# Hybrid attention layer: dilated and top-k latent heads, gating, residual, normalisation

A Trainium2 kernel in raw Bass, and a series of changes to it. Each change is traced through the code, then its result is given.

The kernel turns tiles of `x` on TensorE, splits activations and weights into a high and a low part, and projects them in seven column chunks with three matmuls per product. ScalarE makes the high parts, evacuates PSUM and runs the exponentials; VectorE makes the low parts, the masks and the top-k work; GpSimd does the weight low parts and the rotary steps. Attention then runs over `UNITS`, 16 heads by 8 row tiles, with the transposes of `p` three units and the value products four units behind the scores. Every turn through a shared PSUM bank is listed once in `USES`; its index fixes the `s_tr` count that announces it and, through `freed` and `rounded`, the counts of `s_fa`, `s_fv` and `s_hi`. All ordering between engines and DMA queues comes from such semaphore counts, so each engine must walk the uses in the same order.

## The inputs

The reference program's inputs, by name, type and shape:

~~~text
x: float32 [1, 1024, 1024]
positions: int32 [1, 1024]
norm_in_gain: float32 [1, 1024]
w_in: float32 [1, 1024, 3524]
kv_norm_gain: float32 [1, 128]
w_uk: float32 [1, 128, 64]
w_uv: float32 [1, 8, 128, 64]
idx_k_norm_gain: float32 [1, 64]
branch_norm_gain_a: float32 [1, 512]
branch_norm_gain_b: float32 [1, 512]
w_out: float32 [1, 1024, 1024]
final_norm_gain: float32 [1024]
~~~

## The kernel

This version passes the check below. Parts that the changes do not touch are left out, as marked.

~~~python
import math
import numpy as np
import concourse.bass as bass
from concourse import mybir
from contextlib import ExitStack
F32 = mybir.dt.float32
F32R = mybir.dt.float32r
BF16 = mybir.dt.bfloat16
I32 = mybir.dt.int32
U8 = mybir.dt.uint8
ALU = mybir.AluOpType
ACT = mybir.ActivationFunctionType
P = 128
SEQ = 1024
D = 1024
HD = 64
HA = HB = 8
WIDTH = HA * HD
ROT, HALF = HD // 4, HD // 8
IH = 4
LAT = 128
TOPK = min(256, SEQ // 4)
EPS = 1e-6
THETA = 500000.0
PATTERNS = ((128, 1), (512, 4), (2048, 16))
SPLITS = (WIDTH, WIDTH, WIDTH, WIDTH, WIDTH, LAT, WIDTH, IH * HD, HD, IH)
OFF = [0]
# ... lines 28 to 30 left out
T = SEQ // P
KT = D // P
SCALE = HD ** -0.5
BIG = 1e30
FILL = -3e38
IDXW = IH * HD + HD + IH + LAT
CH_IDX, CH_QA, CH_KA, CH_VA, CH_QB, CH_ZA, CH_ZB, CH_OUT0, CH_OUT1 = range(9)
NIN = 7
CHUNK_COL = {CH_QA: QA0, CH_KA: KA0, CH_VA: VA0, CH_QB: QB0, CH_ZA: ZA0, CH_ZB: ZB0}
CHUNK_W = [IDXW] + [512] * 8
CI_IQ, CI_IK, CI_IW, CI_CKV = 0, IH * HD, IH * HD + HD, IH * HD + HD + IH
NSTAGE = 3
SPILL = 4
SEL = range(TOPK // P, T)
NSEL = len(SEL)
SOFF = {}
# ... lines 47 to 50 left out
STOT = _o
IDX_GROUPS = [(t, k0, min(512, (t + 1) * P - k0)) for t in SEL for k0 in range(0, (t + 1) * P, 512)]
TORD = (7, 0, 6, 1, 5, 2, 4, 3)
HEADS = HA + HB
UNITS = [(head, t) for head in range(HEADS) for t in TORD]
NU = len(UNITS)
TIE_PARTS = 6
TIE_AT = {3 + 5 * n // 3: n for n in range(TIE_PARTS * NSEL)}
LAG_T, LAG_V = 3, 4
SM_SLOTS, PT_SLOTS = 4, 3
PT_PARTS = [[(b, min(4, t + 1 - b)) for b in range(0, t + 1, 4)] for _, t in UNITS]
def prep_names(head):
    return [("q", head, g) for g in range(2)] + [("k", head, g) for g in range(2) if head < HA]
def side_uses(i):
    if i >= NU:
        return []
    head, j = divmod(i, T)
    names = []
    if head == 0 and j < 2:
        names.append(("kbt", j))
    if head + 1 < HEADS and 2 <= j < 2 + len(prep_names(head + 1)):
        names.append(prep_names(head + 1)[j - 2])
    if head >= HA and j == 6:
        names.append(("ya", head - HA))
    return names
def late_uses(i):
    return [("vb", n) for n in range(3 * i, min(3 * i + 3, T))]
IDX_STEPS = {(CH_QA, 1, 3): [("ckv", 0)], (CH_QA, 1, 4): [("ckv", 1)],
             (CH_QA, 1, 5): [("ik", 0), ("ik", 1)], (CH_QA, 1, 6): [("iq", SEL[0])]}
for _i, (_t, _k0, _w) in enumerate(IDX_GROUPS):
    for _h in range(IH):
        _at = (CH_QA * 4 + 1) * KT + 7 + (IH * _i + _h) // 2
        _names = IDX_STEPS.setdefault((_at // (4 * KT), _at // KT % 4, _at % KT), [])
        if _h == 0 and _k0 == 0 and _t + 1 in SEL:
            _names.append(("iq", _t + 1))
        _names.append(("score", _i, _h))
IDX_STEPS[CH_VA, 0, 3] = [("kb",)]
X_STEPS = {(p, k): 2 * p + 2 + n for p in range(T // 2 - 1) for n, k in enumerate((1, 4) if p else (3, 6))}
IDX_TILES = ((0, T - 4), (T - 4, T - 2), (T - 2, T))
def transpose_uses():
    uses = [(("rows",), "V")]
    for t in range(T):
        uses += [(("x", t, g), "V") for g in range(2)]
        if t == 1:
            uses.append((("gains",), "V"))
    for key in sorted(IDX_STEPS):
        uses += [(n, "A" if n[0] in ("ckv", "kb") else "V") for n in IDX_STEPS[key] if n[0] != "score"]
    uses += [(n, "V") for n in prep_names(0)]
    for i in range(NU + LAG_T):
        uses += [(n, "V") for n in side_uses(i)] + [(n, "A") for n in late_uses(i)]
        if i >= LAG_T:
            u = i - LAG_T
            uses += [(("p", u, n), "A" if part == (0, 4) else "V") for n, part in enumerate(PT_PARTS[u])]
    uses += [(("yb", t), "V") for t in range(T)]
    return uses
USES = transpose_uses()
USE_AT = {name: n for n, (name, _) in enumerate(USES)}
def bank_ring():
    banks, before, last = [], [], {}
# ... lines 110 to 117 left out
USE_BANK, USE_BEFORE = bank_ring()
def freed(n):
    return sum(e == "A" for _, e in USES[:n + 1]), sum(e == "V" for _, e in USES[:n + 1])
def rounded(n):
    return sum(e == "V" and name[0] not in ("p", "rows", "gains") for name, e in USES[:n + 1])
def hybrid_layer(nc, x, positions, norm_in_gain, w_in, kv_norm_gain, w_uk, w_uv, idx_k_norm_gain,
# ... lines 124 to 127 left out
    K = 1024
    def at(name, shape, dt, offset):
        size = int(np.prod(shape[1:])) * mybir.dt.size(dt)
        assert base + offset + size <= limit, (name, base + offset + size, limit)
        return nc.alloc_sbuf_tensor_at(name, shape, dt, offset=base + offset)
    cursor = [0]
    def sb(name, shape, dt=F32):
        o = cursor[0]
        cursor[0] += (int(np.prod(shape[1:])) * mybir.dt.size(dt) + 31) // 32 * 32
        return at(name, shape, dt, o)
    def sem(name):
        return ctx.enter_context(nc.semaphore(name))
    with ctx:
# ... lines 141 to 179 left out
        R = o + (32 + 2 * NSTAGE) * K
# ... lines 181 to 189 left out
        Q = R + 64 * K
# ... lines 191 to 194 left out
        S = Q + 32 * K
# ... lines 196 to 205 left out
        V = S + 21 * K
# ... lines 207 to 213 left out
        W = V + 24 * K
# ... lines 215 to 241 left out
        psum = ctx.enter_context(nc.psum_tensor("psum", [P, 8, 512], F32))
        PROJ_BANKS = ((0, 7), (4, 5))
        OBANK = (0, 7)
        OUT_BANKS = ((4, 5), (2, 3), (0, 7))
        q_dram = nc.dram_tensor("qb_spill", [T, P, WIDTH], F32, kind="Internal").ap()
        z_dram = [nc.dram_tensor(f"z{b}_spill", [T, P, WIDTH], F32, kind="Internal").ap() for b in range(2)]
# ... lines 248 to 316 left out
        def tbank(name, lanes=slice(0, P)):
            return psum[lanes, USE_BANK[USE_AT[name]], :]
# ... lines 319 to 325 left out
        def w_split(c):
            return (whi1, wlo1) if c == CH_OUT1 else (whi, wlo)
        def proj_bank(c, t):
            return psum[:, PROJ_BANKS[((c * T + t) // 2) % 2][t % 2], 0:CHUNK_W[c]]
        @block.sync
        def _(sp):
# ... lines 332 to 344 left out
            def x_load(t):
                sp.dma_start(xraw[:, t, :], x[0, t * P:(t + 1) * P, :]).then_inc(s_x[t], 16)
            sp.dma_start(ginr[:, :], norm_in_gain.rearrange("o (t p) -> (o t) p", p=P)).then_inc(s_rows, 16)
            sp.dma_start(posr[:, :], positions.rearrange("o (t p) -> (o t) p", p=P)).then_inc(s_rows, 16)
            for k in range(KT):
# ... lines 350 to 359 left out
            sp.dma_start(uk[:, :], w_uk[0]).then_inc(s_small, 16)
            sp.dma_start(uv[:, :, :], w_uv[0].rearrange("h c d -> c h d")).then_inc(s_small, 16)
            def store_spill(c, t):
                n = (c - CH_QB) * T + t
# ... lines 364 to 379 left out
            for n in range(SPILL):
                sp.wait_ge(s_spill[n], 16 * 3 * T // SPILL)
            sp.wait_ge(s_tr, USE_AT[("k", HA - 1, 1)] + 1)
            sp.dma_start(qb[:, :, :], q_dram.rearrange("t p n -> p t n")).then_inc(s_qb, 16)
            def load_za(t):
                if t >= 2:
                    sp.wait_ge(s_ya, t - 1)
                sp.dma_start(za_in[:, t % 2, :], z_dram[0][t]).then_inc(s_za[t % 2], 16)
            def load_zb(m):
                if m >= 2:
                    sp.wait_ge(s_yb, m - 1)
                sp.dma_start(zb_in[:, m % 2, :, :], z_dram[1][:, :, m * HD:(m + 1) * HD]
                             .rearrange("t p d -> p t d")).then_inc(s_zb[m % 2], 16)
# ... lines 393 to 398 left out
            def load_residual(c, n):
                sp.dma_start(hres[c][:, 2 * n:2 * n + 2, :], xt[:, 2 * n:2 * n + 2, c * 512:(c + 1) * 512])\
                    .then_inc(s_xr[c][n], 16)
            sp.dma_start(fgain[:, :], final_norm_gain.unsqueeze(0).to_broadcast([P, D])).then_inc(s_gend, 16)
            sp.wait_ge(s_tr, USE_AT[("ya", T - 1)] + 1)
            sp.wait_ge(s_yss, T)
            for n in range(T // 2):
                load_residual(1, n)
            sp.wait_ge(s_mk, NU)
            for n in range(T // 2):
                load_residual(0, n)
# ... lines 410 to 418 left out
        def _(pool):
# ... lines 420 to 435 left out
            g.iota(dist[:, :], pattern=[[-1, SEQ]], base=(T - 1) * P, channel_multiplier=1).then_inc(s_const, 1)
            def w_low(n):
                c, k = divmod(n, KT)
                pool.wait_ge(s_whi, n + 1)
                raw, hi = w_landing(n)[0], w_split(c)[0][:, k, 0:CHUNK_W[c]].bitcast(F32)
                g.tensor_tensor(w_split(c)[1][:, k, 0:CHUNK_W[c]], raw, hi, ALU.subtract).then_inc(s_wsplit, 1)
            def lows(c):
                for k in range(KT):
                    w_low(c * KT + k)
            def rstd(dst, src):
                return g.tensor_tensor(dst, src, neg_half[:, 0:src.shape[1]], ALU.pow)
            steps = [0]
            def rope(v, t, heads, done):
                shape = [P, heads, ROT]
                c = cosd[:, t, :, :].rearrange("p a b -> p (a b)").unsqueeze(1).to_broadcast(shape)
                s = sind[:, t, :, :].rearrange("p a b -> p (a b)").unsqueeze(1).to_broadcast(shape)
                g.tensor_tensor(ropeA[:, 0:heads, :], v[:, :, 0:ROT], c, ALU.mult).then_inc(s_ropei, 1)
                g.tensor_tensor(ropeB[:, 0:heads, :], v[:, :, 0:ROT], s, ALU.mult).then_inc(s_ropei, 1)
                pool.wait_ge(s_ropei, steps[0] + 2)
                g.tensor_tensor(v[:, :, 0:HALF], ropeA[:, 0:heads, 0:HALF], ropeB[:, 0:heads, HALF:ROT],
                                ALU.subtract).then_inc(s_ropei, 1)
                g.tensor_tensor(v[:, :, HALF:ROT], ropeA[:, 0:heads, HALF:ROT], ropeB[:, 0:heads, 0:HALF],
                                ALU.add).then_inc(done[0], 1)
                steps[0] += 3
                done[1] += 1
                pool.wait_ge(s_ropei, steps[0])
                pool.wait_ge(done[0], done[1])
# ... lines 463 to 466 left out
            def double(head):
                if head == 1:
                    for n in range(SPILL):
                        pool.wait_ge(s_spill[n], 16 * 3 * T // SPILL)
                if head >= 2:
                    pool.wait_ge(s_tr, USE_AT[("k", head - 2, 1)] + 1)
                src = ka[:, :, head * HD:(head + 1) * HD].unsqueeze(2).to_broadcast([P, T, 2, HD])
                g.tensor_copy(kdup[:, head % 2] if head else kdup0[:, :, :, :], src).then_inc(s_kd, 1)
            roped, roped_i, roped_kb = [s_rope, 0], [s_roi, 0], [s_kbr, 0]
            def rope_tile(c, t):
                pool.wait_ge(s_pev, c * T + t + 1)
                v = {CH_QA: qa[:, t, :], CH_KA: ka[:, t, :], CH_QB: spill[:, t % SPILL, :]}[c]
                rope(v.rearrange("p (h d) -> p h d", d=HD), t, HA, roped)
            pool.wait_ge(s_sin, 4)
            def idx_rstd(n):
                pool.wait_ge(s_mi, n + 1)
                g.tensor_tensor(*(m[:, :].rearrange("p (j t) -> p j t", t=T)[:, :, slice(*IDX_TILES[n])]
                                  for m in (rs_i, ms_i, neg_half)), ALU.pow).then_inc(s_ri, 1)
            def idx_rope(t0, t1):
                for t in range(t0, t1):
                    pool.wait_ge(s_ni, t + 1)
                    rope(proji[:, t, 0:CI_IW].rearrange("p (h d) -> p h d", d=HD), t, IH + 1, roped_i)
            idx_rstd(0)
            for k in range(NSTAGE):
                w_low(CH_QA * KT + k)
            idx_rstd(1)
            idx_rope(0, 2)
            for k in range(NSTAGE, KT):
                w_low(CH_QA * KT + k)
            idx_rope(2, IDX_TILES[1][1])
            idx_rstd(2)
            idx_rope(IDX_TILES[1][1], T)
            for c in range(CH_QA, NIN):
                turned = c in (CH_QA, CH_KA, CH_QB)
                for t in range(6 if turned else 0):
                    rope_tile(c, t)
                for k in range(KT):
                    w_low((c + 1) * KT + k)
                    if c == CH_QA and k == KT - 1:
                        for t in SEL:
                            last = max(i for i, grp in enumerate(IDX_GROUPS) if grp[0] == t)
# ... lines 508 to 513 left out
                if c == CH_VA:
                    pool.wait_ge(s_fa, freed(USE_AT[("kb",)])[0])
                    for t in range(T):
                        rope(kb[:, t, :, :], t, 2, roped_kb)
# ... lines 518 to 538 left out
        def _(act):
            a = nc.scalar
            def w_high(n):
                c, k = divmod(n, KT)
                raw, landed, count = w_landing(n)
                act.wait_ge(landed, count)
                gain = (ginT if c < NIN else gyT)[:, k:k + 1]
                a.activation(raw, raw, ACT.Copy, scale=gain).then_inc(s_wg, 1)
                act.wait_ge(s_wg, n + 1)
                if c == CH_OUT1:
                    act.wait_ge(s_pv, NU)
                elif c:
                    if k < KT - 1:
                        act.wait_ge(s_wused, (c - 1) * (KT - 1) + k + 1)
                    else:
                        act.wait_ge(s_proj, c * T)
                a.activation(w_split(c)[0][:, k, 0:CHUNK_W[c]], raw, ACT.Copy).then_inc(s_whi, 1)
            def part_high(name, dst):
                act.wait_ge(s_tr, USE_AT[name] + 1)
                a.activation(dst, tbank(name, slice(0, dst.shape[0])), ACT.Copy).then_inc(s_hi, 1)
            def bank_copy(name, dst):
                act.wait_ge(s_tr, USE_AT[name] + 1)
                a.activation(dst, tbank(name)[:, 0:dst.free_size()], ACT.Copy).then_inc(s_fa, 1)
            def squares(t):
                if t >= 2:
                    act.wait_ge(s_ss, t - 1)
                a.activation(xsq[:, t % 2, :], xraw[:, t, :], ACT.Square, accum_out=ms[:, t:t + 1])\
                    .then_inc(s_ss, 1)
            def x_high(t):
                for gg in range(2):
                    part_high(("x", t, gg), uhi[:, 4 * gg:4 * gg + 4, t * P:(t + 1) * P])
            act.wait_ge(s_fv, freed(USE_AT[("rows",)])[1])
            for t in range(2):
                w_high(2 * t)
                x_high(t)
                w_high(2 * t + 1)
            for k in range(4, KT):
                w_high(k)
            squares(0)
            squares(1)
            act.wait_ge(s_ang, 1)
            for j in range(2):
                a.activation(sind[:, :, j, :], ang[:, :, :], ACT.Sin).then_inc(s_sin, 1)
                a.activation(cosd[:, :, j, :], ang2[:, :, :], ACT.Sin).then_inc(s_sin, 1)
            def evac(c, t):
                act.wait_ge(s_proj, c * T + t + 1)
                fn, n = ACT.Copy, (c - CH_QB) * T + t
                if c == CH_IDX:
                    act.wait_ge(s_rs, t + 1)
                    dst = proji[:, t, :]
                elif c in (CH_QA, CH_KA):
                    dst = (qa if c == CH_QA else ka)[:, t, :]
                elif c == CH_VA:
                    act.wait_ge(s_isum, IH * len(IDX_GROUPS))
                    dst = va[:, t, :]
                else:
                    if n >= SPILL:
                        act.wait_ge(s_spill[n % SPILL], 16 * (n // SPILL))
                    dst = spill[:, n % SPILL, :]
                    fn = ACT.Copy if c == CH_QB else ACT.Silu
                a.activation(dst, proj_bank(c, t), fn, scale=rs[:, t:t + 1]).then_inc(s_pev, 1)
            def idx_step(name):
                if name[0] == "ckv":
                    bank_copy(name, ckvT[:, name[1] * 512:(name[1] + 1) * 512])
                elif name[0] == "kb":
                    act.wait_ge(s_tr, USE_AT[name] + 1)
                    src = tbank(name).rearrange("p (t d) -> p t d", d=HD).unsqueeze(2).to_broadcast([P, T, 2, HD])
                    a.activation(kb[:, :, :, :], src, ACT.Copy).then_inc(s_fa, 1)
                elif name[0] == "ik":
                    part_high(name, ikhi[:, name[1] * 512:(name[1] + 1) * 512])
                elif name[0] == "iq":
                    t = name[1]
                    if t - 2 in SEL:
                        last = max(i for i, grp in enumerate(IDX_GROUPS) if grp[0] == t - 2)
                        act.wait_ge(s_isc, IH * (last + 1))
                    part_high(name, iqst[0:HD, t % 2, :])
                else:
                    n, w = IH * name[1] + name[2], IDX_GROUPS[name[1]][2]
                    act.wait_ge(s_isc, n + 1)
                    if n >= 4:
                        act.wait_ge(s_isum, n - 3)
                    a.activation(relu[:, n % 4, 0:w], psum[:, 2 + n % 2, 0:w], ACT.Relu).then_inc(s_rel, 1)
            for c in range(NIN):
                for p in range(4):
                    for k in range(KT):
                        if k == (KT - 2 if p == 3 and c > CH_QA else KT - 1):
                            evac(c, 2 * p)
                            evac(c, 2 * p + 1)
                        if c == 0 and (p, k) in X_STEPS:
                            x_high(X_STEPS[p, k])
                            squares(X_STEPS[p, k])
                        if p == 3 and (c + 1) * KT + k < CH_OUT0 * KT + KT - 2:
                            w_high((c + 1) * KT + k)
                        for name in IDX_STEPS.get((c, p, k), ()):
                            idx_step(name)
            def side(name):
                kind, head = name[0], name[1]
                if kind == "kbt":
                    part_high(name, kbhi[:, head * 512:(head + 1) * 512])
                    return
                if kind == "ya":
                    part_high(name, yhi[0][:, :, head * P:(head + 1) * P])
                    return
                cols = slice(name[2] * 512, (name[2] + 1) * 512)
                if head >= 2:
                    act.wait_ge(s_sc, T * (head - 1))
                part_high(name, qst[0:HD, head % 2, cols] if kind == "q" else khi[:, head % 2, cols])
            def y_squares(b, t):
                n = b * T + t
                if b == 0:
                    act.wait_ge(s_ya, t + 1)
                if n >= 2:
                    act.wait_ge(s_yss, n - 1)
                a.activation(ysq[:, n % 2, :], (qa if b == 0 else qb)[:, t, :], ACT.Square,
                             accum_out=ms_y[:, n:n + 1]).then_inc(s_yss, 1)
            for name in prep_names(0):
                side(name)
            w_high(CH_OUT0 * KT + KT - 2)
            w_high(CH_OUT0 * KT + KT - 1)
            for i in range(NU + LAG_T):
                for name in side_uses(i):
                    side(name)
                if i >= LAG_T:
                    u = i - LAG_T
                    for n, (b, nb) in enumerate(PT_PARTS[u]):
                        if USES[USE_AT[("p", u, n)]][1] == "A":
                            if u >= PT_SLOTS:
                                act.wait_ge(s_pv, u - PT_SLOTS + 1)
                            bank_copy(("p", u, n), pt[:, u % PT_SLOTS, b * P:(b + nb) * P])
                if i < NU:
                    head, t = UNITS[i]
                    act.wait_ge(s_mk, i + 1)
                    v = sm[:, i % SM_SLOTS, 0:(t + 1) * P]
                    a.activation(v, v, ACT.Exp, bias=shift[:, i:i + 1], scale=-1.0,
                                 accum_out=denom[:, head, t:t + 1]).then_inc(s_ex, 1)
                    if head >= HA and i % T == T - 1:
                        y_squares(0, head - HA)
                for name in late_uses(i):
                    bank_copy(name, vb[:, name[1], :])
            def yb_high(t):
                part_high(("yb", t), yhi[1][:, :, t * P:(t + 1) * P])
            yb_high(0)
            yb_high(1)
            act.wait_ge(s_yb, HB)
            for t in range(T):
                if t >= 2:
                    yb_high(t)
                y_squares(1, t)
                w_high(CH_OUT1 * KT + t)
            for n in range(2 * T):
                c, t = divmod(n, T)
                act.wait_ge(s_h, n + 1)
                if n >= 2:
                    act.wait_ge(s_hs, n - 1)
                a.activation(ysq[:, n % 2, :], hres[c][:, t, :], ACT.Square, accum_out=ms_o[:, n:n + 1])\
                    .then_inc(s_hs, 1)
        @block.tensor
        def _(pe):
            te = nc.tensor
            def bank_free(name):
                before = USE_BEFORE[USE_AT[name]]
                if before is not None:
                    by_act, by_dve = freed(before)
                    if by_act:
                        pe.wait_ge(s_fa, by_act)
                    if by_dve:
                        pe.wait_ge(s_fv, by_dve)
            def turn(name, tiles):
                bank_free(name)
                b = tbank(name)
                for j, v in enumerate(tiles):
                    ins = te.matmul(b[0:v.shape[1], j * P:(j + 1) * P], v, ident[:, :], start=True, stop=True,
                                    is_transpose=True)
                ins.then_inc(s_tr, 1)
            def both(v):
                return v.rearrange("p a d -> p (a d)")
            def x_turn(t):
                pe.wait_ge(s_x[t], 16)
                for gg in range(2):
                    turn(("x", t, gg), [xraw[:, t, (4 * gg + j) * P:(4 * gg + j + 1) * P] for j in range(4)])
            def gains_turn():
                pe.wait_ge(s_gains, 32)
                bank_free(("gains",))
                te.matmul(tbank(("gains",))[:, 0:KT], gyr[:, :], ident[0:T, 0:T], start=True, stop=True,
                          is_transpose=True).then_inc(s_tr, 1)
            def pair(c, p, src_ready):
                q = c * 4 + p
                if q >= 2:
                    pe.wait_ge(s_pev, 2 * (q - 1))
                w = CHUNK_W[c]
                for k in range(KT):
                    if p == 0:
                        pe.wait_ge(s_wsplit, c * KT + k + 1)
                    for t in (2 * p, 2 * p + 1):
                        dst, cols = proj_bank(c, t), slice(t * P, (t + 1) * P)
                        if k == 0:
                            src_ready(t)
                        te.matmul(dst, uhi[:, k, cols], whi[:, k, 0:w], start=(k == 0), stop=False)
                        te.matmul(dst, uhi[:, k, cols], wlo[:, k, 0:w], start=False, stop=False)
                        ins = te.matmul(dst, ulo[:, k, cols], whi[:, k, 0:w], start=False, stop=(k == KT - 1))
                        if k == KT - 1:
                            ins.then_inc(s_proj, 1)
                        elif p == 3 and t == T - 1:
                            ins.then_inc(s_wused, 1)
                    if c == 0 and (p, k) in X_STEPS:
                        if (p, k) == min(X_STEPS):
                            gains_turn()
                        x_turn(X_STEPS[p, k])
                    for name in IDX_STEPS.get((c, p, k), ()):
                        idx_step(name)
            def idx_step(name):
                if name[0] == "ckv":
                    pe.wait_ge(s_ni, 4 * (name[1] + 1))
                    turn(name, [proji[:, 4 * name[1] + j, CI_CKV:IDXW] for j in range(4)])
                elif name[0] == "kb":
                    bank_free(name)
                    pe.wait_ge(s_fa, freed(USE_AT[("ckv", 1)])[0])
                    for t in range(T):
                        ins = te.matmul(tbank(name)[:, t * HD:(t + 1) * HD], ckvT[:, t * P:(t + 1) * P], uk[:, :],
                                        start=True, stop=True)
                    ins.then_inc(s_tr, 1)
                elif name[0] == "ik":
                    pe.wait_ge(s_ikd, 1)
                    turn(name, [both(ikdup[:, 4 * name[1] + j]) for j in range(4)])
                elif name[0] == "iq":
                    pe.wait_ge(s_roi, name[1] + 1)
                    turn(name, [proji[:, name[1], h * HD:(h + 1) * HD] for h in range(IH)])
                else:
                    _, i, h = name
                    t, k0, w = IDX_GROUPS[i]
                    n = IH * i + h
                    if k0 == 0 and h == 0:
                        pe.wait_ge(s_fv, freed(USE_AT[("iq", t)])[1])
                    if n >= 2:
                        pe.wait_ge(s_rel, n - 1)
                    dst, q = psum[:, 2 + n % 2, 0:w], iqst[:, t % 2, h * P:(h + 1) * P]
                    te.matmul(dst, q, ikhi[:, k0:k0 + w], start=True, stop=False)
                    te.matmul(dst, q, iklo[:, k0:k0 + w], start=False, stop=True).then_inc(s_isc, 1)
            pe.wait_ge(s_const, 3 + HALF + 3 + 1)
            pe.wait_ge(s_posf, 1)
            for n, v in enumerate((ginr, posf)):
                ins = te.matmul(tbank(("rows",))[:, n * T:(n + 1) * T], v[:, :], ident[0:T, 0:T], start=True,
                                stop=True, is_transpose=True)
            ins.then_inc(s_tr, 1)
            x_turn(0)
            x_turn(1)
            for c in range(NIN):
                for p in range(4):
                    pair(c, p, lambda t: pe.wait_ge(s_fv, freed(USE_AT[("x", t, 1)])[1]) if c == 0 else None)
            def b_values(name):
                bank_free(name)
                te.matmul(tbank(name), ckvT[:, name[1] * P:(name[1] + 1) * P],
                          uv[:, :, :].rearrange("p h d -> p (h d)"), start=True, stop=True).then_inc(s_tr, 1)
            def side(name):
                kind, head = name[0], name[1]
                if kind == "ya":
                    pe.wait_ge(s_ya, head + 1)
                    turn(name, [qa[:, head, j * P:(j + 1) * P] for j in range(4)])
                elif kind == "kbt":
                    pe.wait_ge(s_kbr, 4 * (head + 1))
                    turn(name, [both(kb[:, 4 * head + j]) for j in range(4)])
                else:
                    if head == HA and kind == "q":
                        pe.wait_ge(s_qb, 16)
                    if kind == "k":
                        pe.wait_ge(s_kd, head + 1)
                        twice = kdup[:, head % 2] if head else kdup0[:, :, :, :]
                        turn(name, [both(twice[:, 4 * name[2] + j]) for j in range(4)])
                        return
                    src = qa if head < HA else qb
                    cols = slice(head % HA * HD, (head % HA + 1) * HD)
                    turn(name, [src[:, 4 * name[2] + j, cols] for j in range(4)])
            def scores(i):
                head, t = UNITS[i]
                n = (t + 1) * P
                if i >= 2:
                    pe.wait_ge(s_mk, i - 1)
                if i % T == 0:
                    pe.wait_ge(s_fv, freed(USE_AT[prep_names(head)[-1]])[1])
                    if head == HA:
                        pe.wait_ge(s_fv, freed(USE_AT[("kbt", 1)])[1])
                q = qst[:, head % 2, t * P:(t + 1) * P]
                for k0 in range(0, n, 512):
                    w = min(512, n - k0)
                    dst = psum[:, 2 + 2 * (i % 2) + k0 // 512, 0:w]
                    hi = (khi[:, head % 2, :] if head < HA else kbhi)[:, k0:k0 + w]
                    lo = (klo[:, head % 2, :] if head < HA else kblo)[:, k0:k0 + w]
                    te.matmul(dst, q, hi, start=True, stop=False)
                    ins = te.matmul(dst, q, lo, start=False, stop=True)
                ins.then_inc(s_sc, 1)
            def p_turn(u):
                pe.wait_ge(s_ex, u + 1)
                for n, (b, nb) in enumerate(PT_PARTS[u]):
                    turn(("p", u, n), [sm[:, u % SM_SLOTS, (b + j) * P:(b + j + 1) * P] for j in range(nb)])
            def values(u):
                head, t = UNITS[u]
                by_act, by_dve = freed(USE_AT[("p", u, len(PT_PARTS[u]) - 1)])
                pe.wait_ge(s_fa, by_act)
                pe.wait_ge(s_fv, by_dve)
                if u % T == 0 and head >= 2:
                    pe.wait_ge(s_on, head - 1)
# ... lines 840 to 845 left out
                ins.then_inc(s_pv, 1)
            pe.wait_ge(s_rope, 2 * T)
            for n, name in enumerate(prep_names(0)):
                if n == 2:
                    pe.wait_ge(s_pev, NIN * T)
                side(name)
            for i in range(NU + LAG_V):
                for name in side_uses(i):
                    side(name)
                if i < NU:
                    scores(i)
                for name in late_uses(i):
                    b_values(name)
                if LAG_T <= i < NU + LAG_T:
                    p_turn(i - LAG_T)
                if i >= LAG_V:
                    values(i - LAG_V)
            def yb_turn(t):
                if t == 0:
                    pe.wait_ge(s_yb, HB)
                turn(("yb", t), [qb[:, t, j * P:(j + 1) * P] for j in range(4)])
            def out_part(n, b):
                c, t = CH_OUT0 + n // T, n % T
                hi, lo = w_split(c)
                if b == 0 and n == 0:
                    pe.wait_ge(s_fv, freed(USE_AT[("ya", T - 1)])[1])
                if b == 0 and n == 2:
                    pe.wait_ge(s_on, HEADS)
                if b == 0 and n >= 3:
                    pe.wait_ge(s_h, n - 2)
                if b == 1 and c == CH_OUT0:
                    pe.wait_ge(s_fv, freed(USE_AT[("yb", t)])[1])
                dst, cols = psum[:, OUT_BANKS[n % 3][b], :], slice(t * P, (t + 1) * P)
                for j in range(KT // 2):
# ... lines 880 to 903 left out
        def _(dve):
            v = nc.vector
            n_steps = [0]
            def step(ins):
                n_steps[0] += 1
                ins.then_inc(s_v, 1)
                dve.wait_ge(s_v, n_steps[0])
            def part_low(name, dst, hi, lanes=slice(0, P)):
                dve.wait_ge(s_hi, rounded(USE_AT[name]))
                v.tensor_tensor(dst, tbank(name, lanes), hi.bitcast(F32), ALU.subtract).then_inc(s_fv, 1)
            dve.wait_ge(s_rows, 32)
            v.tensor_copy(posf[:, :], posr[:, :]).then_inc(s_posf, 1)
            dve.wait_ge(s_tr, USE_AT[("rows",)] + 1)
            v.tensor_copy(ginT[:, :], tbank(("rows",))[:, 0:T])
            v.tensor_copy(post[:, :], tbank(("rows",))[:, T:2 * T]).then_inc(s_fv, 1)
            def x_mean(t):
                dve.wait_ge(s_ss, t + 1)
                v.tensor_scalar(ms[:, t:t + 1], ms[:, t:t + 1], 1.0 / D, EPS, ALU.mult, ALU.add)\
                    .then_inc(s_mean, 1)
            def u_low(t):
                for gg in range(2):
                    cols = slice(t * P, (t + 1) * P)
                    part_low(("x", t, gg), ulo[:, 4 * gg:4 * gg + 4, cols], uhi[:, 4 * gg:4 * gg + 4, cols])
            def angles():
                flat = [P, T * HALF]
                dve.wait_ge(s_fv, freed(USE_AT[("rows",)])[1])
                dve.wait_ge(s_const, 3 + HALF)
                step(v.tensor_tensor(ang[:, :, :], post[:, :].unsqueeze(2).to_broadcast([P, T, HALF]),
                                     freq[:, :].unsqueeze(1).to_broadcast([P, T, HALF]), ALU.mult))
                step(v.tensor_scalar(turns[:, :, :], ang[:, :, :], 1.0 / (2 * math.pi), None, ALU.mult))
                step(v.tensor_copy(turni[:, :, :], turns[:, :, :]))
                step(v.tensor_copy(turns[:, :, :], turni[:, :, :]))
                c1 = 6.28125
                c2 = float(np.float32(np.round((2 * math.pi - c1) * 2 ** 20) / 2 ** 20))
                c3 = 2 * math.pi - c1 - c2
                for part in (c1, c2, c3):
                    step(v.scalar_tensor_tensor(ang[:, :, :], turns[:, :, :], -part, ang[:, :, :],
                                                ALU.mult, ALU.add))
                top = float(np.float32(3.1415925))
                step(v.tensor_scalar(ang[:, :, :], ang[:, :, :], top, -top, ALU.min, ALU.max))
                step(v.tensor_scalar(turns[:, :, :], ang[:, :, :], -1.0, None, ALU.mult))
                step(v.tensor_tensor(ang2[:, :, :], ang[:, :, :], turns[:, :, :], ALU.max))
                v.tensor_scalar(ang2[:, :, :], ang2[:, :, :], -1.0, math.pi / 2, ALU.mult, ALU.add)\
                    .then_inc(s_ang, 1)
# ... lines 948 to 958 left out
            def strip_end():
                step(v.scalar_tensor_tensor(mult[:, :], dist[:, :], 0.0, mult[:, :], ALU.is_ge, ALU.mult))
                step(v.tensor_scalar(strip[:, :], mult[:, :], 0.0, -BIG, ALU.is_equal, ALU.mult))
                for m in range(2, len(PATTERNS) + 1):
                    step(v.tensor_scalar(hit[:, :], mult[:, :], float(m), math.log(m) / SCALE,
                                         ALU.is_equal, ALU.mult))
                    step(v.tensor_tensor(strip[:, :], strip[:, :], hit[:, :], ALU.add))
            u_low(0)
            u_low(1)
            dve.wait_ge(s_tr, USE_AT[("gains",)] + 1)
            v.tensor_copy(gyT[:, :], tbank(("gains",))[:, 0:KT]).then_inc(s_fv, 1)
            angles()
            x_mean(0)
            x_mean(1)
            dve.wait_ge(s_const, 3 + HALF + 3 + 3)
            for p in range(T // 2 - 1):
                u_low(2 * p + 2)
                u_low(2 * p + 3)
                x_mean(2 * p + 2)
                x_mean(2 * p + 3)
# ... lines 979 to 1027 left out
            dve.wait_ge(s_ifill, NSEL)
            def rows(t):
                return slice(SOFF[t], SOFF[t] + (t + 1) * P)
            def count(op, threshold):
# ... lines 1032 to 1035 left out
            def candf(j):
                return cand[:, j:j + 1].bitcast(F32)
# ... lines 1038 to 1061 left out
            def tie_step(n):
                j, part = divmod(n, TIE_PARTS)
                part -= 1
                w, s = (SEL[j] + 1) * P, score[:, rows(SEL[j])]
                if n == 0:
                    dve.wait_ge(s_wsplit, (NIN + 1) * KT)
                if part == -1:
                    step(v.tensor_scalar(rank[:, 0:w], s, candf(j), None, ALU.is_gt, ALU.add,
                                         accum_out=cnt[:, j:j + 1]))
                    step(v.tensor_scalar(need[:, j:j + 1], cnt[:, j:j + 1], -1.0, float(TOPK),
                                         ALU.mult, ALU.add))
                elif part == 0:
                    step(v.tensor_scalar(eq[:, 0:w], s, candf(j), None, ALU.is_equal))
                elif part == 1:
                    step(v.tensor_tensor_scan(rank[:, 0:w], eq[:, 0:w], eq[:, 0:w], 0.0, ALU.add, ALU.max))
                elif part == 2:
                    step(v.scalar_tensor_tensor(eq[:, 0:w], rank[:, 0:w], need[:, j:j + 1], eq[:, 0:w],
                                                ALU.is_le, ALU.mult))
                elif part == 3:
                    step(v.scalar_tensor_tensor(s, s, candf(j), eq[:, 0:w], ALU.is_gt, ALU.add))
                else:
                    step(v.tensor_scalar(s, s, BIG, -BIG, ALU.mult, ALU.add))
            def y_low(name, b, t):
                cols = slice(t * P, (t + 1) * P)
                part_low(name, ylo[b][:, :, cols], yhi[b][:, :, cols])
            def side(name):
                kind, head = name[0], name[1]
                if kind == "kbt":
                    cols = slice(head * 512, (head + 1) * 512)
                    part_low(name, kblo[:, cols], kbhi[:, cols])
                    return
                if kind == "ya":
                    y_low(name, 0, head)
                    return
                cols = slice(name[2] * 512, (name[2] + 1) * 512)
                if kind == "q":
                    q = qst[:, head % 2, cols]
                    part_low(name, q[HD:P], q[0:HD], slice(0, HD))
                else:
                    part_low(name, klo[:, head % 2, cols], khi[:, head % 2, cols])
            def mask(i):
                head, t = UNITS[i]
                n = (t + 1) * P
                dve.wait_ge(s_sc, i + 1)
                if i >= SM_SLOTS:
                    dve.wait_ge(s_tr, USE_AT[("p", i - SM_SLOTS, len(PT_PARTS[i - SM_SLOTS]) - 1)] + 1)
                b = 2 + 2 * (i % 2)
                src = psum[:, b:b + 2, :].rearrange("p a b -> p (a b)")[:, 0:n]
                v.tensor_tensor_reduce(out=sm[:, i % SM_SLOTS, 0:n], in0=src, in1=mask_of(head, t), scale=-SCALE,
                                       scalar=3e38, op0=ALU.add, op1=ALU.min,
                                       accum_out=shift[:, i:i + 1]).then_inc(s_mk, 1)
# ... lines 1113 to 1122 left out
                    m = head - HA
                    dve.wait_ge(s_on, head + 1)
                    dve.wait_ge(s_zb[m % 2], 16 * (m // 2 + 1))
                    v.tensor_tensor(dst, dst, zb_in[:, m % 2, :, :], ALU.mult).then_inc(s_yb, 1)
            for name in prep_names(0):
                side(name)
            for i in range(NU + LAG_T):
                for name in side_uses(i):
                    side(name)
                if i < NU:
                    mask(i)
                if i >= LAG_T:
                    u = i - LAG_T
                    for n, (b, nb) in enumerate(PT_PARTS[u]):
                        name = ("p", u, n)
                        if USES[USE_AT[name]][1] == "V":
                            dve.wait_ge(s_tr, USE_AT[name] + 1)
                            if u >= PT_SLOTS:
                                dve.wait_ge(s_pv, u - PT_SLOTS + 1)
                            v.tensor_copy(pt[:, u % PT_SLOTS, b * P:(b + nb) * P], tbank(name)[:, 0:nb * P])\
                                .then_inc(s_fv, 1)
                if i in TIE_AT:
                    tie_step(TIE_AT[i])
                if i >= T + LAG_V and (i - LAG_V) % T == 0:
                    normalise((i - LAG_V) // T - 1)
            normalise(HEADS - 1)
            def residual(n):
                c, t = divmod(n, T)
                dve.wait_ge(s_proj, NIN * T + n + 1)
                if t % 2 == 0:
                    dve.wait_ge(s_xr[c][t // 2], 16)
# ... lines 1154 to 1178 left out
_INS = ["x", "positions", "norm_in_gain", "w_in", "kv_norm_gain", "w_uk", "w_uv", "idx_k_norm_gain",
        "branch_norm_gain_a", "branch_norm_gain_b", "w_out", "final_norm_gain"]
def kernel(**inputs):
# ... lines 1182 to 1187 left out
    for name in _INS:
        a = _np.ascontiguousarray(inputs[name])
        arrays[f"in_{name}"] = a
        args.append(nc.dram_tensor(f"in_{name}", a.shape, _mybir.dt.from_np(a.dtype), kind="ExternalInput").ap())
    args.append(nc.dram_tensor("out", (1, SEQ, D), F32, kind="ExternalOutput").ap())
# ... lines 1193 to 1196 left out
~~~

## The check

Each version is built for the chip and then run in the instruction-level simulator with its race detector on. The run must end, and the outputs must be finite and agree with the reference within bounds. A version can fail by a data race (a PSUM bank conflict among them), a semaphore race, a deadlock, NaN or inf, wrong values, a read of memory that it has not written, or a refusal by the build. The simulator fills memory that was never written with NaN and refuses most reads of bytes that still belong to an earlier tile.

## Change 1, to the kernel above

~~~diff
--- before.py
+++ after.py
@@ -70,11 +70,11 @@
         names.append(("kbt", j))
     if head + 1 < HEADS and 2 <= j < 2 + len(prep_names(head + 1)):
         names.append(prep_names(head + 1)[j - 2])
+    if 1 <= i <= 3:
+        names += [("vb", n) for n in range(3 * i - 3, min(3 * i, T))]
     if head >= HA and j == 6:
         names.append(("ya", head - HA))
     return names
-def late_uses(i):
-    return [("vb", n) for n in range(3 * i, min(3 * i + 3, T))]
 IDX_STEPS = {(CH_QA, 1, 3): [("ckv", 0)], (CH_QA, 1, 4): [("ckv", 1)],
              (CH_QA, 1, 5): [("ik", 0), ("ik", 1)], (CH_QA, 1, 6): [("iq", SEL[0])]}
 for _i, (_t, _k0, _w) in enumerate(IDX_GROUPS):
@@ -97,7 +97,7 @@
         uses += [(n, "A" if n[0] in ("ckv", "kb") else "V") for n in IDX_STEPS[key] if n[0] != "score"]
     uses += [(n, "V") for n in prep_names(0)]
     for i in range(NU + LAG_T):
-        uses += [(n, "V") for n in side_uses(i)] + [(n, "A") for n in late_uses(i)]
+        uses += [(n, "A" if n[0] == "vb" else "V") for n in side_uses(i)]
         if i >= LAG_T:
             u = i - LAG_T
             uses += [(("p", u, n), "A" if part == (0, 4) else "V") for n, part in enumerate(PT_PARTS[u])]
@@ -627,12 +627,15 @@
                         if c == 0 and (p, k) in X_STEPS:
                             x_high(X_STEPS[p, k])
                             squares(X_STEPS[p, k])
-                        if p == 3 and (c + 1) * KT + k < CH_OUT0 * KT + KT - 2:
+                        if p == 3:
                             w_high((c + 1) * KT + k)
                         for name in IDX_STEPS.get((c, p, k), ()):
                             idx_step(name)
             def side(name):
                 kind, head = name[0], name[1]
+                if kind == "vb":
+                    bank_copy(name, vb[:, head, :])
+                    return
                 if kind == "kbt":
                     part_high(name, kbhi[:, head * 512:(head + 1) * 512])
                     return
@@ -653,8 +656,6 @@
                              accum_out=ms_y[:, n:n + 1]).then_inc(s_yss, 1)
             for name in prep_names(0):
                 side(name)
-            w_high(CH_OUT0 * KT + KT - 2)
-            w_high(CH_OUT0 * KT + KT - 1)
             for i in range(NU + LAG_T):
                 for name in side_uses(i):
                     side(name)
@@ -673,8 +674,6 @@
                                  accum_out=denom[:, head, t:t + 1]).then_inc(s_ex, 1)
                     if head >= HA and i % T == T - 1:
                         y_squares(0, head - HA)
-                for name in late_uses(i):
-                    bank_copy(name, vb[:, name[1], :])
             def yb_high(t):
                 part_high(("yb", t), yhi[1][:, :, t * P:(t + 1) * P])
             yb_high(0)
@@ -785,13 +784,13 @@
             for c in range(NIN):
                 for p in range(4):
                     pair(c, p, lambda t: pe.wait_ge(s_fv, freed(USE_AT[("x", t, 1)])[1]) if c == 0 else None)
-            def b_values(name):
-                bank_free(name)
-                te.matmul(tbank(name), ckvT[:, name[1] * P:(name[1] + 1) * P],
-                          uv[:, :, :].rearrange("p h d -> p (h d)"), start=True, stop=True).then_inc(s_tr, 1)
             def side(name):
                 kind, head = name[0], name[1]
-                if kind == "ya":
+                if kind == "vb":
+                    bank_free(name)
+                    te.matmul(tbank(name), ckvT[:, head * P:(head + 1) * P],
+                              uv[:, :, :].rearrange("p h d -> p (h d)"), start=True, stop=True).then_inc(s_tr, 1)
+                elif kind == "ya":
                     pe.wait_ge(s_ya, head + 1)
                     turn(name, [qa[:, head, j * P:(j + 1) * P] for j in range(4)])
                 elif kind == "kbt":
@@ -854,8 +853,6 @@
                     side(name)
                 if i < NU:
                     scores(i)
-                for name in late_uses(i):
-                    b_values(name)
                 if LAG_T <= i < NU + LAG_T:
                     p_turn(i - LAG_T)
                 if i >= LAG_V:
@@ -1086,6 +1083,8 @@
                 part_low(name, ylo[b][:, :, cols], yhi[b][:, :, cols])
             def side(name):
                 kind, head = name[0], name[1]
+                if kind == "vb":
+                    return
                 if kind == "kbt":
                     cols = slice(head * 512, (head + 1) * 512)
                     part_low(name, kblo[:, cols], kbhi[:, cols])
~~~

The `vb` uses move from `late_uses` into `side_uses` for `i` from 1 to 3, ahead of `scores(i)`, and the last two `w_high` calls of `CH_OUT0` move ahead of `prep_names(0)`. Two things are to be checked: whether every engine handles the `vb` uses in the order of `USES`, and whether each semaphore those `w_high` calls wait on can reach its count at the new place.

`range(3 * i - 3, min(3 * i, T))` yields `("vb", 0)` to `("vb", 7)` once each over `i` = 1, 2, 3, after that step's `kbt` or `prep_names(1)` turn. `transpose_uses` tags them `"A"` in that list, ahead of any `p` use of the same `i`. TensorE and ScalarE walk `side_uses(i)` in that order and reach `p` afterwards. VectorE returns on `vb`, as `freed` and `rounded` expect. `s_fa` goes from 3 (two `ckv`, one `kb`) to 11 before the first `p` copy. `bank_free` asks only for earlier uses, and ScalarE's sides at `i` stand behind an exponential that needs `scores(i - 1)`, already issued.

`w_high(62)` now follows `evac(6, 7)`, which waits for `s_proj` 56. It needs `s_wused` 6 * 7 + 7 = 49, seven chunks of seven. `w_high(63)` needs `s_proj` 56. TensorE raises both in `pair(6, 3)`, before its own `prep_names(0)`. `s_wg` is ScalarE's own count. The calls overtake four `part_high` calls, whose `s_hi` only `part_low` awaits in the printed lines, so nothing printed makes `landed` hang on them.

Verdict: it passes the check.

Result: the version passed the check.

## Change 2, on top of change 1

~~~diff
--- before.py
+++ after.py
@@ -627,7 +627,7 @@
                         if c == 0 and (p, k) in X_STEPS:
                             x_high(X_STEPS[p, k])
                             squares(X_STEPS[p, k])
-                        if p == 3:
+                        if p == 3 and (c + 1) * KT + k < CH_OUT0 * KT + KT - 2:
                             w_high((c + 1) * KT + k)
                         for name in IDX_STEPS.get((c, p, k), ()):
                             idx_step(name)
@@ -656,6 +656,8 @@
                              accum_out=ms_y[:, n:n + 1]).then_inc(s_yss, 1)
             for name in prep_names(0):
                 side(name)
+            w_high(CH_OUT0 * KT + KT - 2)
+            w_high(CH_OUT0 * KT + KT - 1)
             for i in range(NU + LAG_T):
                 for name in side_uses(i):
                     side(name)
@@ -740,8 +742,6 @@
                         elif p == 3 and t == T - 1:
                             ins.then_inc(s_wused, 1)
                     if c == 0 and (p, k) in X_STEPS:
-                        if (p, k) == min(X_STEPS):
-                            gains_turn()
                         x_turn(X_STEPS[p, k])
                     for name in IDX_STEPS.get((c, p, k), ()):
                         idx_step(name)
@@ -775,7 +775,7 @@
                     te.matmul(dst, q, iklo[:, k0:k0 + w], start=False, stop=True).then_inc(s_isc, 1)
             pe.wait_ge(s_const, 3 + HALF + 3 + 1)
             pe.wait_ge(s_posf, 1)
-            for n, v in enumerate((ginr, posf)):
+            for n, v in enumerate((ginr, posf, gyr)):
                 ins = te.matmul(tbank(("rows",))[:, n * T:(n + 1) * T], v[:, :], ident[0:T, 0:T], start=True,
                                 stop=True, is_transpose=True)
             ins.then_inc(s_tr, 1)
@@ -1128,8 +1128,6 @@
             for i in range(NU + LAG_T):
                 for name in side_uses(i):
                     side(name)
-                if i < NU:
-                    mask(i)
                 if i >= LAG_T:
                     u = i - LAG_T
                     for n, (b, nb) in enumerate(PT_PARTS[u]):
@@ -1140,6 +1138,8 @@
                                 dve.wait_ge(s_pv, u - PT_SLOTS + 1)
                             v.tensor_copy(pt[:, u % PT_SLOTS, b * P:(b + nb) * P], tbank(name)[:, 0:nb * P])\
                                 .then_inc(s_fv, 1)
+                if i < NU:
+                    mask(i)
                 if i in TIE_AT:
                     tie_step(TIE_AT[i])
                 if i >= T + LAG_V and (i - LAG_V) % T == 0:
~~~

The change transposes `gyr` in the `rows` turn, drops the `gains_turn()` call, puts the last two `w_high` calls of `CH_OUT0` back after `prep_names(0)`, and issues `mask(i)` after the `pt` copies. Two things are to be checked: whether the `s_tr` counts taken from `USE_AT` match the turns TensorE issues, and whether the `pt` copies' waits can be met before `mask(i)`.

`USES` still lists `("gains",)` at index 5, but no turn is issued for it. Every later turn raises `s_tr` to one less than its `USE_AT` index plus one: `("x", 3, 1)`, index 9, is awaited at 10 and raises 9, and tile 4 is turned after `src_ready(3)`. ScalarE then withholds `s_hi` 8, VectorE withholds `s_fv` 10, and TensorE sits on that 10 in `src_ready(3)`, a deadlock in the second pair of `CH_IDX`.

At `i` the `pt` copies need `p_turn(i - 3)`. In front of it, `scores(i)` needs `s_mk` `i - 1` and the exponential needs `s_mk` `i - 2`; masks up to `i - 1` are already issued. `s_pv` `i - 5` comes from `values(i - 6)`, two steps back. This place holds.

What is met first is the `rows` turn, TensorE's first. It waits for `s_const` and `s_posf`; `s_posf` follows `s_rows` 32, the loads of `ginr` and `posr`. `pe.wait_ge(s_gains, 32)`, the wait for `gyr`, stood in the dropped `gains_turn()`. The matmul reads `gyr` while the loads into it are unordered against that read: a data race.

Verdict: it fails with a data race.

Result: the version failed with a data race.

~~~text
RaceCondition: Single-core race (core 0)
WRITE(gyr_128) without proper synchronization with prior op READ(gyr_128) which is PE instruction #3, but this WRITE is only synchronized with PE instructions through #0. The current op is SDMA packets on HWDGE queue of SP (qSPDynamicHW) engines 0,1,2,3 (#26 on engine 0).
Prior Instruction I-2510 :  PE Matmult out=[dt.float32@psum_set+3088:[[4096, 128], [1, 8]]] in=[dt.float32@ident_49_set:[[128, 8], [1, 8]], dt.float32@gyr_128_set:[[128, 8], [1, 128]]] start_tensor_calc=True stop_tensor_calc=True is_transpose=True tile_size=(32, 128) tile_position=(0, 0)  update:S[transposed]++1
[cut]
~~~

## Change 3, to the kernel above

~~~diff
--- before.py
+++ after.py
@@ -915,6 +915,7 @@
             v.tensor_copy(posf[:, :], posr[:, :]).then_inc(s_posf, 1)
             dve.wait_ge(s_tr, USE_AT[("rows",)] + 1)
             v.tensor_copy(ginT[:, :], tbank(("rows",))[:, 0:T])
+            v.tensor_copy(gyT[:, :], tbank(("rows",))[:, 2 * T:3 * T])
             v.tensor_copy(post[:, :], tbank(("rows",))[:, T:2 * T]).then_inc(s_fv, 1)
             def x_mean(t):
                 dve.wait_ge(s_ss, t + 1)
@@ -965,8 +966,6 @@
                     step(v.tensor_tensor(strip[:, :], strip[:, :], hit[:, :], ALU.add))
             u_low(0)
             u_low(1)
-            dve.wait_ge(s_tr, USE_AT[("gains",)] + 1)
-            v.tensor_copy(gyT[:, :], tbank(("gains",))[:, 0:KT]).then_inc(s_fv, 1)
             angles()
             x_mean(0)
             x_mean(1)
@@ -1086,6 +1085,8 @@
                 part_low(name, ylo[b][:, :, cols], yhi[b][:, :, cols])
             def side(name):
                 kind, head = name[0], name[1]
+                if kind == "vb":
+                    return
                 if kind == "kbt":
                     cols = slice(head * 512, (head + 1) * 512)
                     part_low(name, kblo[:, cols], kbhi[:, cols])
~~~

VectorE now copies `gyT` from columns `2 * T:3 * T` of the `rows` bank instead of waiting for and copying the `gains` bank, and its `side` returns early for `vb`. Two things are to be checked: whether those columns hold the transposed `gyr` when they are read, and whether `s_fv` reaches every count that `freed` computes from `USES`.

The `rows` turn runs `for n, v in enumerate((ginr, posf))` and writes `tbank(("rows",))[:, n * T:(n + 1) * T]`. With `T` = 8 that fills columns 0 to 7 and 8 to 15. It is use 0 and TensorE's first matmul, so nothing wrote the bank earlier. The new copy reads `2 * T:3 * T`, columns 16 to 23, as soon as `s_tr` reaches 1. `gyr` goes only through `gains_turn`, into the bank of use 5. VectorE therefore reads PSUM that this kernel has not yet written. On a chip, the Trainium skill's PSUM page says a kernel starts with what the previous one left there, so `gyT` would hold stale data.

`USES` still tags `("gains",)` as `"V"`, but the removed copy carried its `.then_inc(s_fv, 1)`, and the new copy has none. After the low parts of `x` tiles 0 to 3 `s_fv` is 1 + 8 = 9, while `freed(USE_AT[("x", 3, 1)])[1]` is 10, which `src_ready(3)` awaits before tile 4 is turned. That second fault lies later. The `vb` return is never taken, since `side_uses` yields no `vb`.

Verdict: it reads memory that it has not written, or goes out of bounds.

Result: the version read memory that it had not written, or went out of bounds.

~~~text
RuntimeError: Attempt to read data for psum tensor psum (id: 1) accessed memory that's uninitialized
~~~
